# A change to a kernel

A Trainium2 kernel in raw Bass. Each change is traced through the code before it is run; then its result is given, and at the end why.

## The inputs

From the reference program:

~~~python
D_MODEL = 1024
BATCH = 1
SEQ = 256
DEPTH = 2
CHUNK = 64
Q_BLOCK = 128
N_MIXERS = 2
ATTN_HEADS = 8
ATTN_HEAD_DIM = D_MODEL // (2 * ATTN_HEADS)
ALIBI_MAX_BIAS = 8.0
MLSTM_INNER = 2 * D_MODEL
MLSTM_HEADS = 4
MLSTM_HEAD_DIM = MLSTM_INNER // MLSTM_HEADS
MLSTM_CONV = 4
QKV_BLOCK = 4
FFN_DENSE = ((8 * D_MODEL // 3 + 127) // 128) * 128
N_EXPERTS = 8
TOP_K = 2
FFN_EXPERT = 7 * D_MODEL // 2
N_ATTN_LAYERS = (DEPTH + 1) // 2
N_MLSTM_LAYERS = DEPTH // 2
NORM_EPS = 1e-6
kernel_name = 'hybrid_diffattn_mlstm_moe_trunk'
_drawn_inputs = setup_inputs
def setup_inputs(seed: int = 0) -> dict:
    key = jax.random.key(seed)
    ks = jax.random.split(key, 32)
    f32 = jnp.float32
    D, NA, NM = D_MODEL, N_ATTN_LAYERS, N_MLSTM_LAYERS
    DI, NH, DA = MLSTM_INNER, MLSTM_HEADS, ATTN_HEAD_DIM
    G = DI // QKV_BLOCK
    def nrm(k, shape, scale):
        return jax.random.normal(k, shape, f32) * scale
    b_gate = jnp.concatenate([nrm(ks[19], (NM, NH), 0.1),
                              jnp.linspace(3.0, 6.0, NH, dtype=f32)[None, :] + nrm(ks[20], (NM, NH), 0.1)], axis=-1)
    return {
        'x': nrm(ks[0], (BATCH, SEQ, D), 1.0),
        'c': nrm(ks[1], (BATCH, D), 1.0),
        'mod_w': nrm(ks[2], (DEPTH, D, 6 * D), D ** -0.5),
        'mod_b': nrm(ks[3], (DEPTH, 6 * D), 0.02),
        'norm_g': 1.0 + nrm(ks[4], (DEPTH, 4, D), 0.05),
        'attn_w_in': nrm(ks[5], (NA, D, 3 * D), D ** -0.5),
        'attn_w_out': nrm(ks[6], (NA, D, D), D ** -0.5),
        'attn_lambda': nrm(ks[7], (NA, 4, DA), 0.1),
        'attn_subln': 1.0 + nrm(ks[8], (NA, 2 * DA), 0.05),
        'ffn_w_gate': nrm(ks[9], (NA, D, FFN_DENSE), D ** -0.5),
        'ffn_w_up': nrm(ks[10], (NA, D, FFN_DENSE), D ** -0.5),
        'ffn_w_down': nrm(ks[11], (NA, FFN_DENSE, D), FFN_DENSE ** -0.5),
        'mlstm_w_in': nrm(ks[12], (NM, D, 2 * DI), D ** -0.5),
        'mlstm_conv_w': nrm(ks[13], (NM, MLSTM_CONV, DI), MLSTM_CONV ** -0.5),
        'mlstm_conv_b': nrm(ks[14], (NM, DI), 0.02),
        'mlstm_w_q': nrm(ks[15], (NM, G, QKV_BLOCK, QKV_BLOCK), QKV_BLOCK ** -0.5),
        'mlstm_w_k': nrm(ks[16], (NM, G, QKV_BLOCK, QKV_BLOCK), QKV_BLOCK ** -0.5),
        'mlstm_w_v': nrm(ks[17], (NM, G, QKV_BLOCK, QKV_BLOCK), QKV_BLOCK ** -0.5),
        'mlstm_w_gate': nrm(ks[18], (NM, 3 * DI, 2 * NH), (3 * DI) ** -0.5),
        'mlstm_b_gate': b_gate,
        'mlstm_skip': 1.0 + nrm(ks[21], (NM, DI), 0.05),
        'mlstm_norm': 1.0 + nrm(ks[22], (NM, DI), 0.05),
        'mlstm_w_out': nrm(ks[23], (NM, DI, D), DI ** -0.5),
        'moe_w_router': nrm(ks[24], (NM, D, N_EXPERTS), D ** -0.5),
        'moe_b_router': nrm(ks[25], (NM, N_EXPERTS), 0.01),
        'moe_w_gate': nrm(ks[26], (NM, N_EXPERTS, D, FFN_EXPERT), D ** -0.5),
        'moe_w_up': nrm(ks[27], (NM, N_EXPERTS, D, FFN_EXPERT), D ** -0.5),
        'moe_w_down': nrm(ks[28], (NM, N_EXPERTS, FFN_EXPERT, D), FFN_EXPERT ** -0.5),
    }
def setup_inputs(seed=0):
    import zlib
    import numpy as np
    out = dict(_drawn_inputs(seed))
    spreads = {}
    factors = {}
    for name, (base, spread) in spreads.items():
        noise = np.random.default_rng([zlib.crc32(name.encode()), seed]).standard_normal(out[name].shape)
        drawn = base * np.exp(spread * noise) if base else spread * noise
        out[name] = __import__('jax').numpy.asarray(drawn.astype(out[name].dtype))
    for name, factor in factors.items():
        out[name] = (out[name] * factor).astype(out[name].dtype)
    return out
~~~

## The kernel

This version passes the check below. Parts that the changes do not touch are left out, as marked.

~~~python
from contextlib import ExitStack
import concourse.bass as bass
from concourse import mybir
ALU = mybir.AluOpType
ACT = mybir.ActivationFunctionType
F32 = mybir.dt.float32
I32 = mybir.dt.int32
U32 = mybir.dt.uint32
AX_X = mybir.AxisListType.X
P = 128
D = 1024
KT = D // P
S = 256
TT = S // P
HEADS, HD, DA = 8, 128, 64
FF = ((8 * D // 3 + 127) // 128) * 128
FT = FF // P
INNER = 2 * D
IT = INNER // P
MH, MD = 4, 512
MK = MD // P
CONV = 4
E = 8
# ... lines 24 to 29 left out
SLOTS = 7
SLOT = 4096
WC = 512
DK = SLOT // D
UB = 4
def chunk_plan():
    up = lambda m, j, n=WC: (m, j * WC, n, "pe")
    mod = lambda layer, j: (f"mod{layer}", j * WC, WC, "dve")
    plan = [mod(0, j) for j in range(4)]
    after = {0: [4, 5], 1: [6], 2: [7, 8], 3: [9], 4: [10], 5: [11]}
    for j in range(6):
        plan += [up("attn_in", j)] + [mod(0, m) for m in after[j]]
    plan += [("attn_out", k, DK, "pe") for k in range(0, KT, DK)]
    for j in range(6):
        n = min(WC, FF - j * WC)
        plan += [up("gate", j, n), up("up", j, n), mod(1, 2 * j), mod(1, 2 * j + 1)]
    k = 0
    for n in [4, 4, 4, 4, 2, 2, 2]:
        plan.append(("down", k, n, "pe"))
        k += n
    plan += [up("mlstm_in", j) for j in range(8)]
    plan += [("mlstm_out", k, DK, "pe") for k in range(0, IT, DK)]
# ... lines 52 to 54 left out
EC = 3 * FE // WC
assert NPRE % SLOTS == 0 and EC % SLOTS == 0
PRE_USES = NPRE // SLOTS
FILLS = {}
FILLS["attn"] = 1 + KT // 2
# ... lines 60 to 67 stand in the diff
        self.n = start
    def next(self, k=1):
        self.n += k
        return self.n
def trunk(nc, a, out):
    with ExitStack() as ctx:
        def sb(name, shape, dt=F32):
            return ctx.enter_context(nc.sbuf_tensor(name, shape, dt))
        def sem(name):
            return ctx.enter_context(nc.semaphore(name))
        ring = sb("ring", [P, SLOTS, SLOT])
        x = sb("x", [P, TT, D])
        hT = sb("hT", [P, KT, S])
# ... lines 81 to 95 left out
        qkv_blocks = sb("qkv_blocks", [P, 3, IT, 4])
        w_gates = sb("w_gates", [P, 3 * IT, 2 * MH])
        b_gates = sb("b_gates", [P, 2 * MH])
        w_router = sb("w_router", [P, KT, E])
        b_router = sb("b_router", [P, E])
# ... lines 101 to 148 left out
        rows = area(3 * P, after_acc).rearrange("p (r n) -> p r n", r=3)
        qT = area(2048, after_acc + 3 * P).rearrange("p (k s) -> p k s", k=KT)
        kT = area(2048).rearrange("p (k s) -> p k s", k=KT)
# ... lines 152 to 155 left out
        oT = area(2048).rearrange("p (k s) -> p k s", k=KT)
        dist = area(384)
        lam_in = area(4 * DA).rearrange("p (i n) -> p i n", i=4)
        hid = area(FT * S, after_acc).rearrange("p (k s) -> p k s", k=FT)
        PAD = CONV - 1
        xm = area(IT * (S + PAD), 0).rearrange("p (k s) -> p k s", k=IT)
        xc = area(IT * S).rearrange("p (k s) -> p k s", k=IT)
        k_in = area(IT * S).rearrange("p (k s) -> p k s", k=IT)
        v_in = area(TT * INNER).rearrange("p (t d) -> p t d", t=TT)
        vT2 = area(2 * S).rearrange("p (b s) -> p b s", b=2)
        m_share = at[0]
# ... lines 167 to 173 stand in the diff
        hx = ye
        y_sum = area(TT * D).rearrange("p (t d) -> p t d", t=TT)
        scat = area(TT * S).rearrange("p (t s) -> p t s", t=TT)
# ... lines 177 to 179 left out
        ps = ctx.enter_context(nc.psum_tensor("ps", [P, 8, 512], F32))
        cA, cB, cC = 0, P, 2 * P
        conv_w = lambda j, t: vecs[:, cA + j * IT + t:cA + j * IT + t + 1]
# ... lines 183 to 185 left out
        c_cols = vecs[:, cB:cB + KT]
        norm_g = lambda layer, i: vecs[:, cB + 8 + (layer * 4 + i) * KT:cB + 8 + (layer * 4 + i + 1) * KT]
        subln = vecs[:, cB + 72:cB + 73]
        mod_b = vecs[:, cC:cC + 96].rearrange("p (l n) -> p l n", l=2)
# ... lines 190 to 195 stand in the diff
        freed = sem("freed")
        u_full = sem("u_full")
        u_free = sem("u_free")
# ... lines 199 to 221 left out
        silu_ready = sem("silu_ready")
# ... lines 223 to 227 left out
        logf_ln = sem("logf_ln")
        logf_ready = sem("logf_ready")
# ... lines 230 to 235 stand in the diff
        route = sem("route")
        counts_ready = sem("counts_ready")
        sel_ready = sem("sel_ready")
        scat_full = sem("scat_full")
        scat_ready = sem("scat_ready")
        ye_ready = sem("ye_ready")
# ... lines 242 to 247 stand in the diff
        def weights(matrix, first, n):
            if matrix.startswith("mod"):
                w = a["mod_w"][int(matrix[3])]
            else:
                w = {"attn_in": a["attn_w_in"], "attn_out": a["attn_w_out"], "gate": a["ffn_w_gate"],
                     "up": a["ffn_w_up"], "down": a["ffn_w_down"], "mlstm_in": a["mlstm_w_in"],
# ... lines 254 to 257 left out
        def slot_up(s, n=WC):
            return ring[:, s, 0:KT * n].rearrange("p (k n) -> p k n", n=n)
        def slot_down(s, k=DK):
            return ring[:, s, 0:k * D].rearrange("p (k n) -> p k n", n=D)
        order = {(m, f): i for i, (m, f, n, r) in enumerate(PLAN)}
        read_by = []
        n_mod = n_down = n_y = 0
        for m, f, n, r in PLAN:
            j = f // WC
            if r == "dve":
                n_mod += 1
                read_by.append((acc_ready, n_mod))
            elif m == "attn_in":
                read_by.append((u_full, FILLS["attn"] + 2 * (j + 1)))
# ... lines 272 to 278 stand in the diff
            else:
                n_down += 1
                read_by.append((pe_read, n_down))
        def wait_chunk(eng, i):
            eng.wait_ge(landed[i % SLOTS], 16 * (i // SLOTS + 1))
        def expert_chunk(sp, e, c):
            s = c % SLOTS
            n_up = 2 * (FE // WC)
            if c < n_up:
                w = a["moe_w_gate"] if c % 2 == 0 else a["moe_w_up"]
                src = w[0][e].rearrange("(k p) n -> p k n", p=P)[:, :, (c // 2) * WC:(c // 2 + 1) * WC]
                sp.dma_start(slot_up(s), src).then_inc(landed[s], 16)
            else:
                j = c - n_up
# ... lines 293 to 298 stand in the diff
                    sp.wait_ge(*read_by[i - SLOTS])
                dst = slot_down(i % SLOTS, n) if m in ("attn_out", "down", "mlstm_out") else slot_up(i % SLOTS, n)
                sp.dma_start(dst, weights(m, f, n)).then_inc(landed[i % SLOTS], 16)
            with sp.Fori(0, E) as e:
                for c in range(EC):
                    sp.wait_ge(freed, e * EC + (c + 1))
                    expert_chunk(sp, e, c)
            sp.wait_ge(x_new, 4)
            sp.dma_start(out[0].rearrange("(t p) d -> p t d", p=P), x[:]).then_inc(stored, 16)
            sp.wait_ge(stored, 16)
        def pool_program(pool):
            steps = Count()
# ... lines 311 to 323 stand in the diff
            pool.affine_select(out=tri[:], in_=tri[:], compare_op=ALU.is_ge, fill=0.0, base=0,
                               pattern=[[1, P]], channel_multiplier=-1)
# ... lines 326 to 337 left out
            pool.iota(dist[:, P:3 * P], pattern=[[1, S]], base=-P, channel_multiplier=-1,
                      allow_small_or_imprecise_dtypes=True).then_inc(consts, 1)
            def power(n, src, dst, width):
                pool.wait_ge(var_ready, n)
                pool.tensor_tensor(dst, src, exponent[:, 0:width], ALU.pow).then_inc(rstd_ready, 1)
            power(1, var, rstd, TT)
            power(2, var16, rstd16, TT * HEADS)
            for n in range(3, 7):
# ... lines 346 to 352 stand in the diff
                pool.tensor_tensor(
                    bd[:, t % 2].rearrange("p m (g o) -> p m g o", o=4),
                    qkv_blocks[:, :, t, :].unsqueeze(2).broadcast_to([P, 3, P // 4, 4]),
                    block4[:].unsqueeze(1).unsqueeze(3).broadcast_to([P, 3, P // 4, 4]),
                    ALU.mult).then_inc(bd_ready, 1)
            for h in range(MH):
# ... lines 359 to 361 left out
        def act_program(act):
            steps = Count()
# ... lines 364 to 386 stand in the diff
                else:
                    act.wait_ge(x_new, n)
# ... lines 389 to 391 left out
            def normed_x(n, powers):
                act.wait_ge(rstd_ready, powers)
                for t in range(TT):
                    ins = act.activation(xn[:, t], x[:, t], ACT.Copy, scale=rstd[:, t:t + 1])
                ins.then_inc(xn_ready, 1)
            def squares_y(n):
# ... lines 398 to 401 left out
                for i in range(4):
                    ins = act.activation(junk(i), ps[:, 4 + i], ACT.Square, accum_out=sq_sum[:, i:i + 1])
# ... lines 404 to 409 stand in the diff
            normed_x(0, 1)
            def exps(h):
# ... lines 412 to 419 left out
            def move_aT(h):
# ... lines 421 to 423 left out
                act.activation(aT[:, h % 2], ps[:, 4 + h % 2, 0:384], ACT.Copy).then_inc(aT_ready, 1)
            def move_o(h):
                act.wait_ge(o_full, h + 1)
                act.activation(o_nat[:, :, h * HD:(h + 1) * HD],
                               ps[:, 6 + h % 2, 0:S].rearrange("p (t d) -> p t d", t=TT), ACT.Copy).then_inc(o_ready, 1)
# ... lines 429 to 439 left out
            for ft in range(FT):
                act.wait_ge(u_full, u + ft + 1)
                act.activation(hid[:, ft, :], ps[:, (u + ft) % UB, 0:S], ACT.Silu).then_inc(silu_ready, 1)
# ... lines 443 to 445 left out
            for j in range(4):
                act.wait_ge(conv_ready, j + 1)
                for t in range(4 * j, 4 * j + 4):
                    ins = act.activation(xc[:, t], xc[:, t], ACT.Silu, bias=conv_b(t))
# ... lines 450 to 453 left out
            for h in range(MH):
                act.wait_ge(rmax_ready, h + 1)
                b = h % 2
# ... lines 457 to 468 stand in the diff
            act.wait_ge(route, 1)
            act.activation(rt[:, :, 3, 1], rt[:, :, 3, 0], ACT.Exp).then_inc(route, 1)
            act.wait_ge(counts_ready, 1)
            act.wait_ge(hx_ready, 2)
            act.nop().then_inc(silu_moe, 2)
            act.nop().then_inc(turn_free, 2)
# ... lines 475 to 499 stand in the diff
            act.wait_ge(y_added, 1 + E)
            for t in range(TT):
# ... lines 502 to 514 stand in the diff
                with eng.Else():
                    body(e, P // 2)
                eng.nop()
        def pe_program(pe):
            u = Count()
            reads = Count()
            def bank():
                n = u.next()
                if n > UB:
                    pe.wait_ge(u_free, n - UB)
                return ps[:, (n - 1) % UB]
            def chunk(m, f, n=WC):
# ... lines 527 to 529 left out
            def mod_sum(layer, j, n):
                pe.wait_ge(acc_ready, n + 1)
                dst = ps[:, 7 if (layer == 1 or j < 4) else 6]
# ... lines 533 to 539 left out
            def transposes(src):
                for i in range(KT // 2):
# ... lines 542 to 546 left out
                    ins.then_inc(u_full, 1)
            def broadcast_gate(diagonals):
                pe.wait_ge(diag_ready, diagonals)
                for i in range(2):
                    b = bank()
                    pe.matmul(b, ones[:], scratch[:, i * 512:(i + 1) * 512], start=True, stop=True).then_inc(u_full, 1)
# ... lines 553 to 571 left out
            pe.wait_ge(consts, 1)
            pe.wait_ge(rows_loaded, 16 * 8)
# ... lines 574 to 576 left out
            ins.then_inc(u_full, 1)
# ... lines 578 to 582 left out
            pe.wait_ge(u_free, u.n)
            after = {0: [4, 5], 1: [6], 2: [7, 8], 3: [9], 4: [10], 5: [11]}
            for j in range(6):
                i = chunk("attn_in", j * WC)
                w = slot_up(i % SLOTS)
                for g in range(2):
# ... lines 589 to 595 left out
                    ins.then_inc(u_full, 1)
# ... lines 597 to 603 left out
            pe.wait_ge(u_free, u.n)
            pe.wait_ge(t_free, 2)
            def scores(h):
                for c in range(2):
# ... lines 608 to 610 left out
                    pe.matmul(b[:, P:3 * P], qT[r, h, P:2 * P], kT[r, h, :], start=True, stop=True).then_inc(u_full, 1)
# ... lines 612 to 637 left out
            pe.wait_ge(u_free, u.n)
# ... lines 639 to 641 left out
            pe.wait_ge(u_free, u.n)
            assert u.n == FILLS["ffn"], u.n
            pe.wait_ge(t_free, 3)
            for j in range(6):
                n = min(WC, FF - j * WC)
                ig, iu = chunk("gate", j * WC), chunk("up", j * WC)
                wg, wu = slot_up(ig % SLOTS, n), slot_up(iu % SLOTS, n)
                for c in range(n // P):
# ... lines 650 to 652 left out
                    ins.then_inc(u_full, 1)
# ... lines 654 to 661 left out
            pe.wait_ge(u_free, u.n - 2)
            first = 0
            chunks = []
            for n in [4, 4, 4, 4, 2, 2, 2]:
                chunks.append((first, n))
# ... lines 667 to 669 left out
            pe.wait_ge(u_free, u.n)
            def mlstm_in(j):
                i = chunk("mlstm_in", j * WC)
                w = slot_up(i % SLOTS)
                for g in range(2):
                    b = bank()
                    for c in range(2):
                        ins = up_tile(b[:, c * S:(c + 1) * S], w, 2 * g + c)
                    ins.then_inc(u_full, 1)
            for j in range(4):
                mlstm_in(j)
# ... lines 681 to 687 stand in the diff
                    for m, src in enumerate((xm[:, t, PAD:PAD + S], k_in[:, t], vT2[:, t % 2])):
                        ins = pe.matmul(ps[:, 4 + tt, 0:2 * MH], src[:, r], w_gates[:, m * IT + t, :],
                                        start=(t == 0 and m == 0), stop=(t == IT - 1 and m == 2))
                ins.then_inc(gates_full, 1)
            for t in range(IT):
# ... lines 693 to 695 left out
                xt = xm[:, t, PAD:PAD + S]
# ... lines 697 to 699 left out
                pe.matmul(b[:, S + P:2 * S], xt[:, P:S], blocks[:, 2], start=True, stop=True).then_inc(u_full, 1)
                b = bank()
                pe.matmul(b[:, 0:S], blocks[:, 0], xc[:, t], start=True, stop=True)
                pe.matmul(b[:, S:2 * S], blocks[:, 1], xc[:, t], start=True, stop=True).then_inc(u_full, 1)
# ... lines 704 to 709 left out
            pe.matmul(ps[:, 6, MH:2 * MH], tri[:], logf[:, 1], start=False, stop=True).then_inc(cum_full, 1)
# ... lines 711 to 713 left out
            def m_scores(h):
# ... lines 715 to 721 left out
                ins.then_inc(u_full, 1)
            def m_values(h, scored):
                w, wT = head_weights(h)
                pe.wait_ge(u_free, scored)
# ... lines 726 to 728 left out
                ins.then_inc(u_full, 1)
                pe.wait_ge(u_free, u.n)
                c = slice(h * MD, (h + 1) * MD)
                pe.matmul(ps[:, 6], wT[:, 0:P], v_in[:, 0, c], start=True, stop=True)
                pe.matmul(ps[:, 7], wT[:, P:2 * P], v_in[:, 0, c], start=True, stop=False)
                pe.matmul(ps[:, 7], wT[:, 2 * P:3 * P], v_in[:, 1, c], start=False, stop=True).then_inc(num_full, 1)
            def m_turn(h):
                pe.wait_ge(hh_ready, h + 1)
                for g in range(2):
                    b = bank()
                    for c in range(2):
                        for t in range(TT):
                            k = MK * h + 2 * g + c
                            ins = pe.transpose(b[:, c * S + t * P:c * S + (t + 1) * P], v_in[:, t, k * P:(k + 1) * P], ident[:])
                    ins.then_inc(u_full, 1)
# ... lines 744 to 758 stand in the diff
            pe.wait_ge(t_free, 6)
            for t in range(TT):
                for k in range(KT):
                    ins = pe.matmul(ps[:, 4 + t, 0:E], hT[:, k, t * P:(t + 1) * P], w_router[:, k, :],
                                    start=(k == 0), stop=(k == KT - 1))
# ... lines 764 to 767 left out
            pe.matmul(b[:, 0:E], tri_strict[:], chosen(0), start=True, stop=True)
            pe.matmul(b[:, E:2 * E], ones[:], chosen(0), start=True, stop=False)
            pe.matmul(b[:, E:2 * E], tri_strict[:], chosen(1), start=False, stop=True)
            pe.matmul(b[:, 2 * E:3 * E], ones[:], chosen(0), start=True, stop=False)
            pe.matmul(b[:, 2 * E:3 * E], ones[:], chosen(1), start=False, stop=True).then_inc(logits_full, 1)
            broadcast_gate(6)
            assert u.n == FILLS["moe"], u.n
            def expert(e, width):
                tiles, sw = shape_of(width)
# ... lines 777 to 781 left out
                for st in range(tiles):
                    for t in range(TT):
                        ins = pe.transpose(ps[:, 4, st * S + t * P:st * S + (t + 1) * P],
                                           selw[:, t, st * P:(st + 1) * P], ident[:])
                ins.then_inc(scat_full, 1)
                for i in range(KT // 2):
# ... lines 788 to 794 left out
                def step(n):
                    j, st = n // tiles, n % tiles
                    arrived(2 * j)
                    arrived(2 * j + 1)
                    if n >= 2:
# ... lines 800 to 809 stand in the diff
                    pe.wait_ge(hx_ready, step_count(e, n, tiles))
                    if n >= 2:
                        pe.wait_ge(turn_free, step_count(e, n - 2, tiles))
                    elif n == 0:
                        pe.wait_ge(scat_ready, e + 1)
                    for c in range(4):
                        ins = pe.transpose(ps[:, 6 + n % 2, c * P:(c + 1) * P], hx[:, n % 2, c * P:(c + 1) * P], ident[:])
                        if c == 0 and chunks_read:
                            ins.then_inc(freed, chunks_read)
                    ins.then_inc(turn_full, 2 // tiles)
                for n in range(EJ * tiles + 1):
                    if n < EJ * tiles:
                        step(n)
                    if n:
                        last_tile = n < EJ * tiles and n % tiles == tiles - 1
                        turn(n - 1, (4 if tiles == 1 and n == 1 else 2) if last_tile else 0)
# ... lines 826 to 847 stand in the diff
            pe.nop().then_inc(turn_full, 2)
            pe.wait_ge(counts_ready, 1)
            with pe.Fori(0, E) as e:
                by_width(pe, e, expert)
        def dve_program(dve):
# ... lines 853 to 860 left out
            def full():
                n = u.next()
                dve.wait_ge(u_full, n)
                return ps[:, (n - 1) % UB]
# ... lines 865 to 878 left out
            def emptied(ins):
                return ins.then_inc(u_free, 1)
            def variance(src, n_sums, sq):
                dve.wait_ge(sq_ready, sq)
                if n_sums == 2:
                    link(dve.tensor_tensor(var, sq_sum[:, 0:4:2], sq_sum[:, 1:4:2], ALU.add))
                    src = var
                dve.tensor_scalar(var, src, 1.0 / D, EPS, ALU.mult, ALU.add).then_inc(var_ready, 1)
# ... lines 887 to 900 left out
            def gate_rows():
                for i in range(2):
                    emptied(dve.tensor_copy(gate_bc[:, i * 512:(i + 1) * 512], full()))
                dve.wait_ge(u_free, u.n)
# ... lines 905 to 916 left out
                dve.tensor_tensor(x[:, t], x[:, t], scratch, ALU.add).then_inc(x_new, 1)
                xs.next()
# ... lines 919 to 925 stand in the diff
            link(dve.scalar_tensor_tensor(out=dist, in0=dist, scalar=-1.0, in1=dist, op0=ALU.mult, op1=ALU.max))
            dve.memset(dist[0:CHUNK, CHUNK:P], BIG)
# ... lines 928 to 938 left out
            dve.tensor_tensor(modc[:, 0, 0:16], ps[:, 7, 0:16], mod_b[:, 0, 0:16], ALU.add).then_inc(t_free, 1)
            dve.wait_ge(t_free, 1)
            link(dve.scalar_tensor_tensor(out=mul_c[:, 0], in0=modc[:, 0, 8:16], scalar=1.0, in1=norm_g(0, 0),
# ... lines 942 to 960 left out
            dve.tensor_tensor(modc[:, 0, 16:48], ps[:, 6, 16:48], mod_b[:, 0, 16:48], ALU.add).then_inc(t_free, 1)
# ... lines 962 to 967 left out
            def logits(h):
# ... lines 969 to 975 left out
                dve.wait_ge(u_free, u.n)
# ... lines 977 to 1008 left out
            dve.tensor_tensor(o16, o16, rstd16.unsqueeze(2).broadcast_to([P, TT * HEADS, HD]), ALU.mult).then_inc(on_ready, 1)
# ... lines 1010 to 1016 left out
            for j in range(6):
                n = min(WC, FF - j * WC)
                for c in range(n // P):
                    ft = 4 * j + c
                    b = full()
                    dve.wait_ge(silu_ready, ft + 1)
# ... lines 1023 to 1029 left out
            dve.tensor_tensor(modc[:, 1], ps[:, 7, 0:48], mod_b[:, 1], ALU.add).then_inc(t_free, 1)
# ... lines 1031 to 1040 left out
            dve.wait_ge(consts, 2)
            for j in range(4):
                for g in range(2):
                    t0 = 4 * j + 2 * g
                    emptied(dve.tensor_copy(xm[:, t0:t0 + 2, PAD:PAD + S], full().rearrange("p (k s) -> p k s", k=2)))
                dve.wait_ge(u_free, u.n)
# ... lines 1047 to 1066 left out
            dve.wait_ge(gates_full, IT)
# ... lines 1068 to 1098 left out
            def weigh(h):
# ... lines 1100 to 1108 left out
                dve.wait_ge(u_free, u.n)
# ... lines 1110 to 1115 left out
            def outputs(h):
# ... lines 1117 to 1121 left out
                for t in range(TT):
                    ins = dve.bn_stats(bn6[:, t], v_in[:, t, c])
# ... lines 1124 to 1129 left out
                for t in range(TT):
                    ins = dve.tensor_scalar(v_in[:, t, c], v_in[:, t, c], mean_var[:, t, 0:1], rstd[:, t:t + 1],
                                            ALU.subtract, ALU.mult)
                ins.then_inc(hh_ready, 1)
            def turned_outputs(h):
                for g in range(2):
                    b = full()
                    for c in range(2):
                        t = MK * h + 2 * g + c
# ... lines 1139 to 1157 stand in the diff
            add_output(lambda t, c: ps[:, 4 + 2 * t + c])
            variance(sq_sum[:, 0:2], 1, 7)
# ... lines 1160 to 1163 left out
            for t in range(TT):
                ins = dve.tensor_tensor(logit[:, t], ps[:, 4 + t, 0:E], b_router[:], ALU.add)
# ... lines 1166 to 1192 left out
            dve.tensor_copy(counts[:], ps[:, 6, 2 * E:3 * E]).then_inc(counts_ready, 1)
            for t in range(TT):
                ins = dve.tensor_copy(per_e[:, :, t], ps[:, 6, t * E:(t + 1) * E])
# ... lines 1196 to 1199 left out
            dve.memset(ye, 0.0).then_inc(hx_ready, 2)
            dve.wait_ge(counts_ready, 1)
            assert u.n == FILLS["moe"], u.n
            def expert(e, width):
                tiles, sw = shape_of(width)
# ... lines 1205 to 1211 stand in the diff
                                            ALU.is_equal, ALU.mult)
                ins.then_inc(sel_ready, 1)
                for i in range(KT // 2):
                    dve.wait_ge(gather_full, e * (KT // 2) + (i + 1))
                    for j in range(2):
                        k = 2 * i + j
# ... lines 1218 to 1227 stand in the diff
                for t in range(TT):
                    for c in range(2):
                        r = slice(c * 512, (c + 1) * 512)
                        ins = dve.tensor_tensor(y_sum[:, t, r], y_sum[:, t, r], ps[:, 4 + 2 * t + c], ALU.add)
                ins.then_inc(y_added, 1)
            with dve.Fori(0, E) as e:
# ... lines 1234 to 1236 left out
        silu_moe = sem("silu_moe")
# ... lines 1238 to 1242 left out
        turn_free = sem("turn_free")
# ... lines 1244 to 1278 left out
~~~

## The check

Each version is built for the chip and then run in the instruction-level simulator with its race detector on. The run must end, and the outputs must be finite and agree with the reference within bounds. A version can fail by a data race, a semaphore race, a deadlock, NaN or inf, wrong values, a read of memory that it has not written, or a refusal by the build. The simulator fills memory that was never written with NaN and refuses most reads of bytes that still belong to an earlier tile.

## Change 1, to the kernel above

~~~diff
--- before.py
+++ after.py
@@ -60,8 +60,10 @@
 FILLS["ffn"] = FILLS["attn"] + 12 + 2 * HEADS + 2 + KT // 2 + KT // 2
 FILLS["x_m"] = FILLS["ffn"] + FT + 2 + KT // 2
 FILLS["qkv"] = FILLS["x_m"] + 8
-FILLS["z"] = FILLS["qkv"] + 2 * IT + 4 * MH
-FILLS["moe"] = FILLS["z"] + IT // 2 + 2 + KT // 2 + 2
+FILLS["cell"] = FILLS["qkv"] + 2 * IT
+FILLS["moe"] = FILLS["cell"] + 6 * MH + 2 + KT // 2 + 2
+def fills_after_z(h):
+    return FILLS["cell"] + (6 * h - 2 if h else 0) + 3
 EJ = FE // WC
 class Count:
     def __init__(self, start=0):
@@ -167,7 +169,6 @@
         bd = area(2 * 3 * P, m_share).rearrange("p (b m o) -> p b m o", b=2, m=3)
         dw = area(2 * 384, m_share).rearrange("p (b n) -> p b n", b=2)
         diag_m = area(512, m_share)
-        zs = v_in[:, 0, 0:1024].rearrange("p (b k s) -> p b k s", b=2, k=2)
         xg = area(KT * S, 2048).rearrange("p (k s) -> p k s", k=KT)
         eh = area(ET * S).rearrange("p (k s) -> p k s", k=ET)
         ye = area(TT * D).rearrange("p (t d) -> p t d", t=TT)
@@ -190,6 +191,8 @@
         consts = sem("consts")
         x_loaded = sem("x_loaded")
         rows_loaded = sem("rows_loaded")
+        rows_clear = sem("rows_clear")
+        lam_loaded = sem("lam_loaded")
         small_loaded = sem("small_loaded")
         landed = [sem(f"landed{s}") for s in range(SLOTS)]
         pe_read = sem("pe_read")
@@ -230,6 +233,7 @@
         cum_full = sem("cum_full")
         rmax_ready = sem("rmax_ready")
         dw_ready = sem("dw_ready")
+        m_out_ready = sem("m_out_ready")
         num_full = sem("num_full")
         hh_ready = sem("hh_ready")
         logits_full = sem("logits_full")
@@ -242,6 +246,8 @@
         spread = sem("spread")
         y_added = sem("y_added")
         stored = sem("stored")
+        def z_in(h):
+            return xm[:, MK * h:MK * (h + 1), PAD:PAD + S]
         def head_weights(h):
             k = k_in[:, MK * h:MK * (h + 1), :].rearrange("p k s -> p (k s)")
             return k[:, 0:384], k[:, 384:768]
@@ -272,7 +278,7 @@
             elif m in ("gate", "up"):
                 read_by.append((u_full, FILLS["ffn"] + min(4 * (j + 1), FT)))
             elif m == "mlstm_in":
-                read_by.append((u_full, (FILLS["x_m"] if j < 4 else FILLS["z"]) + 2 * (j % 4 + 1)))
+                read_by.append((u_full, FILLS["x_m"] + 2 * (j + 1) if j < 4 else fills_after_z(j - 4)))
             elif f + n == {"attn_out": KT, "down": FT, "mlstm_out": IT}[m]:
                 n_y += 1
                 read_by.append((y_full, n_y))
@@ -293,6 +299,16 @@
                 src = a["moe_w_down"][0][e].rearrange("(k p) n -> p k n", p=P)[:, j * DK:(j + 1) * DK, :]
                 sp.dma_start(slot_down(s), src).then_inc(landed[s], 16)
         def sp_program(sp):
+            sp.wait_ge(rows_clear, 1)
+            cw = a["mlstm_conv_w"][0]
+            sp.dma_start(rows[0:64, 0, :], cw.rearrange("j (t p) -> (j t) p", p=P)).then_inc(rows_loaded, 16)
+            sp.dma_start(rows[64:80, 0, :], a["mlstm_conv_b"][0].rearrange("(t p) -> t p", p=P)).then_inc(rows_loaded, 16)
+            sp.dma_start(rows[80:96, 0, :], a["mlstm_skip"][0].rearrange("(t p) -> t p", p=P)).then_inc(rows_loaded, 16)
+            sp.dma_start(rows[96:112, 0, :], a["mlstm_norm"][0].rearrange("(t p) -> t p", p=P)).then_inc(rows_loaded, 16)
+            sp.dma_start(rows[0:8, 1, :], a["c"][0].rearrange("(t p) -> t p", p=P)).then_inc(rows_loaded, 16)
+            sp.dma_start(rows[8:72, 1, :], a["norm_g"].rearrange("l i (t p) -> (l i t) p", p=P)).then_inc(rows_loaded, 16)
+            sp.dma_start(rows[72:73, 1, :], a["attn_subln"]).then_inc(rows_loaded, 16)
+            sp.dma_start(rows[0:96, 2, :], a["mod_b"].rearrange("l (t p) -> (l t) p", p=P)).then_inc(rows_loaded, 16)
             sp.dma_start(x[:], a["x"][0].rearrange("(t p) d -> p t d", p=P)).then_inc(x_loaded, 16)
             for i, (m, f, n, r) in enumerate(PLAN):
                 if i >= SLOTS:
@@ -311,13 +327,13 @@
             def link(ins):
                 ins.then_inc(pstep, 1)
                 pool.wait_ge(pstep, steps.next())
+            pool.memset(rows, 0.0).then_inc(rows_clear, 1)
             pool.memset(exponent, -0.5)
             pool.memset(ones[:], 1.0)
             pool.memset(ident[:], 0.0)
             pool.memset(tri[:], 1.0)
             pool.memset(tri_strict[:], 1.0)
             pool.memset(causal[:], 0.0)
-            pool.memset(rows, 0.0)
             link(pool.memset(block4[:], 1.0))
             pool.affine_select(out=ident[:], in_=ident[:], compare_op=ALU.not_equal, fill=1.0, base=0,
                                pattern=[[-1, P]], channel_multiplier=1)
@@ -346,7 +362,7 @@
                 power(n, var, rstd, TT)
             pool.wait_ge(u_free, FILLS["x_m"])
             pool.memset(xm[:, :, 0:PAD], 0.0).then_inc(consts, 1)
-            pool.wait_ge(small_loaded, 16 * 8)
+            pool.wait_ge(small_loaded, 16 * 7)
             for t in range(IT):
                 if t >= 2:
                     pool.wait_ge(gates_full, t - 1)
@@ -364,23 +380,7 @@
             def link(ins):
                 ins.then_inc(astep, 1)
                 act.wait_ge(astep, steps.next())
-            act.dma_start(lam_in[:], a["attn_lambda"][0].unsqueeze(0).broadcast_to([P, 4, DA])).then_inc(small_loaded, 16)
-            act.wait_ge(consts, 1)
-            cw = a["mlstm_conv_w"][0]
-            act.dma_start(rows[0:64, 0, :], cw.rearrange("j (t p) -> (j t) p", p=P)).then_inc(rows_loaded, 16)
-            act.dma_start(rows[64:80, 0, :], a["mlstm_conv_b"][0].rearrange("(t p) -> t p", p=P)).then_inc(rows_loaded, 16)
-            act.dma_start(rows[80:96, 0, :], a["mlstm_skip"][0].rearrange("(t p) -> t p", p=P)).then_inc(rows_loaded, 16)
-            act.dma_start(rows[96:112, 0, :], a["mlstm_norm"][0].rearrange("(t p) -> t p", p=P)).then_inc(rows_loaded, 16)
-            act.dma_start(rows[0:8, 1, :], a["c"][0].rearrange("(t p) -> t p", p=P)).then_inc(rows_loaded, 16)
-            act.dma_start(rows[8:72, 1, :], a["norm_g"].rearrange("l i (t p) -> (l i t) p", p=P)).then_inc(rows_loaded, 16)
-            act.dma_start(rows[72:73, 1, :], a["attn_subln"]).then_inc(rows_loaded, 16)
-            act.dma_start(rows[0:96, 2, :], a["mod_b"].rearrange("l (t p) -> (l t) p", p=P)).then_inc(rows_loaded, 16)
-            for m, name in enumerate(("mlstm_w_q", "mlstm_w_k", "mlstm_w_v")):
-                act.dma_start(qkv_blocks[:, m], a[name][0].rearrange("(t g) i o -> (g i) t o", g=P // 4)).then_inc(small_loaded, 16)
-            act.dma_start(w_gates[:], a["mlstm_w_gate"][0].rearrange("(k p) n -> p k n", p=P)).then_inc(small_loaded, 16)
-            act.dma_start(b_gates[:], a["mlstm_b_gate"].broadcast_to([P, 2 * MH])).then_inc(small_loaded, 16)
-            act.dma_start(w_router[:], a["moe_w_router"][0].rearrange("(k p) n -> p k n", p=P)).then_inc(small_loaded, 16)
-            act.dma_start(b_router[:], a["moe_b_router"].broadcast_to([P, E])).then_inc(small_loaded, 16)
+            act.dma_start(lam_in[:], a["attn_lambda"][0].unsqueeze(0).broadcast_to([P, 4, DA])).then_inc(lam_loaded, 16)
             def squares_x(n):
                 if n == 0:
                     act.wait_ge(x_loaded, 16)
@@ -404,6 +404,12 @@
                 ins.then_inc(sq_ready, 1)
             act.wait_ge(u_free, 1)
             act.activation(cond[:], c_cols, ACT.Silu).then_inc(cond_ready, 1)
+            for m, name in enumerate(("mlstm_w_q", "mlstm_w_k", "mlstm_w_v")):
+                act.dma_start(qkv_blocks[:, m], a[name][0].rearrange("(t g) i o -> (g i) t o", g=P // 4)).then_inc(small_loaded, 16)
+            act.dma_start(w_gates[:], a["mlstm_w_gate"][0].rearrange("(k p) n -> p k n", p=P)).then_inc(small_loaded, 16)
+            act.dma_start(b_gates[:], a["mlstm_b_gate"].broadcast_to([P, 2 * MH])).then_inc(small_loaded, 16)
+            act.dma_start(w_router[:], a["moe_w_router"][0].rearrange("(k p) n -> p k n", p=P)).then_inc(small_loaded, 16)
+            act.dma_start(b_router[:], a["moe_b_router"].broadcast_to([P, E])).then_inc(small_loaded, 16)
             act.wait_ge(lam_ready, 1)
             act.activation(lam_e, lam_s, ACT.Exp).then_inc(lam_ready, 1)
             squares_x(0)
@@ -457,12 +463,9 @@
                 act.activation(e_m, m_sum, ACT.Exp, scale=-1.0)
                 act.activation(dw[:, b, 0:P], dw[:, b, 0:P], ACT.Exp, bias=neg_m[:, 0:1])
                 act.activation(dw[:, b, P:3 * P], dw[:, b, P:3 * P], ACT.Exp, bias=neg_m[:, 1:2]).then_inc(dw_ready, 1)
-            u = FILLS["z"]
-            for i in range(IT // 2):
-                act.wait_ge(u_full, u + i + 1)
-                if i >= 2:
-                    act.wait_ge(u_free, u + i - 1)
-                act.activation(zs[:, i % 2].rearrange("p k s -> p (k s)"), ps[:, (u + i) % UB], ACT.Silu).then_inc(silu_ready, 1)
+            for h in range(MH):
+                act.wait_ge(u_free, fills_after_z(h))
+                act.activation(z_in(h), z_in(h), ACT.Silu).then_inc(silu_ready, 1)
             squares_y(3)
             squares_x(3)
             normed_x(3, 12)
@@ -475,25 +478,28 @@
             def expert(e, width):
                 tiles, sw = shape_of(width)
                 act.wait_ge(scat_full, e + 1)
-                act.activation(scat[0:sw, 0:tiles, :],
-                               ps[0:sw, 4, 0:tiles * S].rearrange("p (t s) -> p t s", t=tiles), ACT.Copy).then_inc(scat_ready, 1)
+                act.activation(scat[:, 0:tiles, :],
+                               ps[:, 4, 0:tiles * S].rearrange("p (t s) -> p t s", t=tiles), ACT.Copy).then_inc(scat_ready, 1)
                 for n in range(EJ * tiles + 1):
                     if n < EJ * tiles:
                         act.wait_ge(step_full, step_count(e, n, tiles))
                         if n >= 2:
                             act.wait_ge(turn_full, step_count(e, n - 2, tiles))
-                        act.activation(hx[0:sw, n % 2, 0:WC], ps[0:sw, 2 * (n % 2)], ACT.Silu).then_inc(silu_moe, 2 // tiles)
+                        r = slice(0, sw[n % tiles])
+                        act.activation(hx[r, n % 2, 0:WC], ps[r, 2 * (n % 2)], ACT.Silu).then_inc(silu_moe, 2 // tiles)
                     if n:
                         m = n - 1
                         act.wait_ge(turn_full, step_count(e, m, tiles))
-                        act.activation(eh[:, 4 * (m // tiles):4 * (m // tiles) + 4, (m % tiles) * P:(m % tiles) * P + sw],
-                                       ps[:, 6 + m % 2].rearrange("p (c s) -> p c s", c=4)[:, :, 0:sw],
+                        j, st = m // tiles, m % tiles
+                        act.activation(eh[:, 4 * j:4 * j + 4, st * P:st * P + sw[st]],
+                                       ps[:, 6 + m % 2].rearrange("p (c s) -> p c s", c=4)[:, :, 0:sw[st]],
                                        ACT.Copy).then_inc(turn_free, 2 // tiles)
                 act.wait_ge(freed, e * EC + (SLOTS + EC))
                 for st in range(tiles):
                     for n in range(2):
-                        src = ps[P // 2:P, 5] if width < P and n else ps[0:sw, 4 + 2 * st + n]
-                        ins = act.activation(ye[0:sw, st, n * 512:(n + 1) * 512], src, ACT.Copy)
+                        r = second_half(sw[st]) if n else slice(0, sw[st])
+                        src = ps[r, 4 + 2 * st + n]
+                        ins = act.activation(ye[0:sw[st], st, n * 512:(n + 1) * 512], src, ACT.Copy)
                 ins.then_inc(ye_ready, 1)
             with act.Fori(0, E) as e:
                 by_width(act, e, expert)
@@ -502,13 +508,19 @@
                 ins = act.activation(xn[:, t], y_sum[:, t], ACT.Square, accum_out=sq_sum[:, t:t + 1])
             ins.then_inc(sq_ready, 1)
         def shape_of(width):
-            return (width + P - 1) // P, min(width, P)
+            return (width + P - 1) // P, [min(width - t, P) for t in range(0, width, P)]
+        def second_half(sw):
+            return slice(P // 2, P) if sw < P else slice(0, P)
         def step_count(e, n, tiles):
             return e * (2 * EJ) + (2 + (n + 1) * (2 // tiles))
         def by_width(eng, e, body):
             n = eng.value_load(counts[0:1, bass.ds(e, 1)], min_val=0, max_val=S)
             with eng.If(n > P):
-                body(e, S)
+                with eng.If(n > P + P // 2):
+                    body(e, S)
+                with eng.Else():
+                    body(e, P + P // 2)
+                eng.nop()
             with eng.Else():
                 with eng.If(n > P // 2):
                     body(e, P)
@@ -681,7 +693,7 @@
             def gate_products(t):
                 pe.wait_ge(u_free, FILLS["qkv"] + 2 * (t + 1))
                 if t == 0:
-                    pe.wait_ge(small_loaded, 16 * 8)
+                    pe.wait_ge(small_loaded, 16 * 7)
                     pe.wait_ge(t_free, 5)
                 for tt in range(TT):
                     r = slice(tt * P, (tt + 1) * P)
@@ -744,15 +756,13 @@
             for h in range(MH):
                 m_scores(h)
                 scored = u.n
+                mlstm_in(4 + h)
                 if h:
                     m_turn(h - 1)
                 m_values(h, scored)
             m_turn(MH - 1)
-            assert u.n == FILLS["z"], u.n
-            for j in range(4, 8):
-                mlstm_in(j)
             broadcast_gate(5)
-            pe.wait_ge(u_free, u.n - 2)
+            pe.wait_ge(m_out_ready, MH)
             project("mlstm_out", [(k, DK) for k in range(0, IT, DK)], xc, 5)
             transposes_x(3)
             pe.wait_ge(u_free, u.n)
@@ -800,10 +810,10 @@
                         pe.wait_ge(hx_ready, step_count(e, n - 2, tiles))
                     wg, wu = slot_up((2 * j) % SLOTS), slot_up((2 * j + 1) % SLOTS)
                     b = 2 * (n % 2)
-                    low = slice(P // 2, P) if width < P else slice(0, P)
+                    low = second_half(sw[st])
                     for k in range(KT):
-                        x_k = xg[:, k, st * P:st * P + sw]
-                        pe.matmul(ps[0:sw, b], x_k, wg[:, k, :], start=(k == 0), stop=(k == KT - 1))
+                        x_k = xg[:, k, st * P:st * P + sw[st]]
+                        pe.matmul(ps[0:sw[st], b], x_k, wg[:, k, :], start=(k == 0), stop=(k == KT - 1))
                         ins = pe.matmul(ps[low, b + 1], x_k, wu[:, k, :], start=(k == 0), stop=(k == KT - 1))
                     ins.then_inc(step_full, 2 // tiles)
                 def turn(n, chunks_read):
@@ -826,22 +836,22 @@
                 for j in range(ET // DK):
                     c = 2 * EJ + j
                     arrived(c)
-                    pe.wait_ge(turn_free, step_count(e, EJ * tiles - 1, tiles) if j == 0 else step_count(e, EJ * tiles - 1, tiles))
+                    pe.wait_ge(turn_free, step_count(e, EJ * tiles - 1, tiles))
                     w = slot_down(c % SLOTS)
-                    for k in range(DK):
-                        ft = DK * j + k
-                        for st in range(tiles):
+                    for st in range(tiles):
+                        for k in range(DK):
+                            ft = DK * j + k
                             for n in range(2):
-                                dst = ps[P // 2:P, 5] if width < P and n else ps[0:sw, 4 + 2 * st + n]
-                                ins = pe.matmul(dst, eh[:, ft, st * P:st * P + sw],
+                                r = second_half(sw[st]) if n else slice(0, sw[st])
+                                ins = pe.matmul(ps[r, 4 + 2 * st + n], eh[:, ft, st * P:st * P + sw[st]],
                                                 w[:, k, n * 512:(n + 1) * 512], start=(ft == 0), stop=(ft == ET - 1))
                     ins.then_inc(freed, 1)
                 pe.wait_ge(ye_ready, e + 1)
                 for t in range(TT):
                     for n in range(2):
                         for st in range(tiles):
-                            ins = pe.matmul(ps[:, 4 + 2 * t + n], scat[0:sw, st, t * P:(t + 1) * P],
-                                            ye[0:sw, st, n * 512:(n + 1) * 512], start=(st == 0), stop=(st == tiles - 1))
+                            ins = pe.matmul(ps[:, 4 + 2 * t + n], scat[0:sw[st], st, t * P:(t + 1) * P],
+                                            ye[0:sw[st], st, n * 512:(n + 1) * 512], start=(st == 0), stop=(st == tiles - 1))
                 ins.then_inc(spread, 1)
             pe.wait_ge(u_free, u.n)
             pe.nop().then_inc(step_full, 2)
@@ -919,7 +929,7 @@
             b = full()
             emptied(dve.tensor_copy(vecs[:], b[:, 0:3 * P]))
             dve.wait_ge(u_free, 1)
-            dve.wait_ge(small_loaded, 16 * 8)
+            dve.wait_ge(lam_loaded, 16)
             link(dve.tensor_tensor(lam_in[:, 0:4:2], lam_in[:, 0:4:2], lam_in[:, 1:4:2], ALU.mult))
             dve.tensor_reduce(lam_s, lam_in[:, 0:4:2], AX_X, ALU.add).then_inc(lam_ready, 1)
             dve.wait_ge(consts, 1)
@@ -1139,19 +1149,21 @@
                         ins = dve.scalar_tensor_tensor(out=xc[:, t], in0=b[:, c * S:(c + 1) * S], scalar=norm_m(t),
                                                        in1=xc[:, t], op0=ALU.mult, op1=ALU.add)
                     emptied(ins)
+                dve.wait_ge(u_free, u.n)
+                dve.wait_ge(silu_ready, FT + h + 1)
+                dve.tensor_tensor(xc[:, MK * h:MK * (h + 1)], xc[:, MK * h:MK * (h + 1)], z_in(h), ALU.mult)\
+                    .then_inc(m_out_ready, 1)
             for h in range(MH):
                 exponents(h)
                 weigh(h)
+                for g in range(2):
+                    t0 = MK * h + 2 * g
+                    emptied(dve.tensor_copy(xm[:, t0:t0 + 2, PAD:PAD + S], full().rearrange("p (k s) -> p k s", k=2)))
                 if h:
                     turned_outputs(h - 1)
                 turned_weights(h)
                 outputs(h)
             turned_outputs(MH - 1)
-            dve.wait_ge(u_free, u.n)
-            for i in range(IT // 2):
-                b = full()
-                dve.wait_ge(silu_ready, FT + i + 1)
-                emptied(dve.tensor_tensor(xc[:, 2 * i:2 * i + 2], xc[:, 2 * i:2 * i + 2], zs[:, i % 2], ALU.mult))
             gate_diagonals(2)
             gate_rows()
             variance(None, 2, 6)
@@ -1205,7 +1217,7 @@
                 dve.tensor_copy(cur[:], per_e[:, bass.ds(e, 1), :].rearrange("p a n -> p (a n)")).then_inc(cur_ready, 1)
                 dve.wait_ge(cur_ready, e + 1)
                 for t in range(TT):
-                    n = max(width, P)
+                    n = tiles * P
                     dve.tensor_scalar(sel[:, t, 0:n], slot_iota[:, 0:n], cur[:, t:t + 1], cur[:, 2 + t:3 + t],
                                       ALU.is_equal, ALU.mult)
                     ins = dve.tensor_scalar(selw[:, t, 0:n], slot_iota[:, 0:n], cur[:, t:t + 1], cur[:, 4 + t:5 + t],
@@ -1218,10 +1230,10 @@
                         ins = dve.tensor_scalar(xg[:, k, 0:width], ps[:, i, j * S:j * S + width], mul_c[:, 3, k:k + 1],
                                                 modc[:, 1, 24 + k:25 + k], ALU.mult, ALU.add)
                 ins.then_inc(xg_ready, 1)
-                up = slice(P // 2, P) if width < P else slice(0, P)
                 for n in range(EJ * tiles):
+                    r, up = slice(0, sw[n % tiles]), second_half(sw[n % tiles])
                     dve.wait_ge(silu_moe, step_count(e, n, tiles))
-                    dve.tensor_tensor(hx[0:sw, n % 2, 0:WC], hx[0:sw, n % 2, 0:WC], ps[up, 2 * (n % 2) + 1],
+                    dve.tensor_tensor(hx[r, n % 2, 0:WC], hx[r, n % 2, 0:WC], ps[up, 2 * (n % 2) + 1],
                                       ALU.mult).then_inc(hx_ready, 2 // tiles)
                 dve.wait_ge(y_added, e + 1)
                 dve.wait_ge(spread, e + 1)
~~~

### Trace

1. Hunks in diff order.
 - FILLS: "z" is replaced by "cell", "moe" is restated, and `fills_after_z` is new.
 - `zs` (in `v_in`) is removed.
 - New semaphores: `rows_clear`, `lam_loaded`, `m_out_ready`. New view `z_in(h)` over `xm`.
 - `read_by` for mlstm_in chunks 4..7.
 - SP takes the eight `rows` DMAs. Pool moves the `rows` memset first. `small_loaded` thresholds go from 8 to 7 DMAs.
 - ACT drops those DMAs and issues the seven small ones after `cond`.
 - ACT's z SiLU loop now works on `z_in(h)` in place.
 - ACT, PE and DVE expert code: `sw` becomes a list, and a width of 192 is added.
 - PE: `mlstm_in(4 + h)` goes into the head loop, and a wait on `m_out_ready` is added.
 - DVE: z copies per head, and the gating multiply moves into `turned_outputs`.

2. Fill counts. Per head the PE fills 1 (scores), 2 (`mlstm_in`), 2 (`m_turn(h - 1)`, only if h) and 1 (values). Head 0 makes 4, and each later head makes 6. Before head h the count is 6h-2, plus 3 after z: h=0 gives cell+3, h=1 gives cell+7, h=3 gives cell+19. That matches `fills_after_z`. The end is 22+2 = 24 = 6*MH. The old sum from qkv was 32+16+8+2+4+2 = 64, and the new one is 32+24+2+4+2 = 64. The `FILLS["moe"]` assertion keeps its value.

3. Does DVE drain the banks in PE's order? DVE runs `weigh(h)` (1), two z copies, `turned_outputs(h-1)` (2), then `turned_weights`/`outputs`. That is scores, z, z, turn, turn, values, the PE's order. This suspicion closes.

4. Rows loading. Pool runs `pool.memset(rows, 0.0).then_inc(rows_clear, 1)`, SP waits for 1 before its eight DMAs, and PE waits `rows_loaded, 16 * 8`. Eight increments of 16 give 128. Closed by those lines.

5. Small loads. Seven DMAs remain on `small_loaded`: 3 for q/k/v, then w_gates, b_gates, w_router and b_router, so 112 = 16*7. `lam_in` has its own semaphore, awaited by DVE at 16 just before its first printed use. DVE no longer waits on `small_loaded` itself, yet it later reads `b_router`. PE waits `small_loaded, 16 * 7` at t == 0 before its `gates_full` increments, and DVE waits `gates_full, IT`, so the order carries through PE.

6. Does writing z into `xm` collide with readers? The readers are PE's gate products, v blocks and scores (whose fill DVE drains before the z copies), and DVE's convolution. `dve.wait_ge(gates_full, IT)` precedes the head loop. The v matmuls on `xt` end in `u_full` fills of the qkv phase, whose counts lie below the first z fill that DVE awaits, and the Trainium skill states that matmuls start and complete in program order. No overlap shows.

7. ACT's SiLU for head h: `act.wait_ge(u_free, fills_after_z(h))` follows the DVE copy's increment, so the input is there. For h=0 it needs cell+3, met by one release for scores and two z copies. The data side is sound.

8. Where does that SiLU sit in ACT's stream? The preceding loop is `for h in range(MH): act.wait_ge(rmax_ready, h + 1)`, ending in `.then_inc(dw_ready, 1)`. The new `for h in range(MH):` stands at the same indentation, after it. ACT's order is therefore: wait rmax 1, exps 0; wait rmax 2, exps 1; wait rmax 3, exps 2; wait rmax 4, exps 3; only then SiLU of z_in(0). The Trainium skill's PSUM page calls the ScalarE queue strict FIFO, so a later SiLU cannot pass a blocked wait.

9. What does DVE need in the meantime? `turned_outputs(h)` now contains `dve.wait_ge(silu_ready, FT + h + 1)`. The old code awaited FT+1 for the first z SiLU, so the count before z is FT, and nothing but the z loop lifts it to FT+1.
 - Trip h=0: `exponents(0)`, `weigh(0)`, two copies, `turned_weights(0)`, `outputs(0)`.
 - Trip h=1: `exponents(1)`, `weigh(1)`, two copies, then `turned_outputs(0)`, which waits for silu_ready FT+1.
 - `exponents(2)` comes only at trip h=2.

10. Could `rmax_ready` reach 3 and 4 before that wait? The increment itself is in left-out lines. The printed ones settle it in practice: ACT rewrites `dw[:, b]` in place with `b = h % 2` after `rmax_ready` reaches h+1, so head 2's block needs buffer 0 after head 0 has been weighed, and it is filled per head by DVE's `exponents(h)`. At trip 1 only `exponents(0)` and `exponents(1)` have run, so `rmax_ready` stands at 2. ACT waits for 3.

11. The cycle: DVE in `turned_outputs(0)` waits for ACT's first z SiLU; ACT waits for `rmax_ready` 3 from `exponents(2)`, which is behind DVE's own wait. PE cannot break it: after `m_turn(0)`, `m_values(1, ...)` reaches `pe.wait_ge(u_free, u.n)`, which DVE's later drains must meet. The old code had the SiLU wait after `turned_outputs(MH - 1)`, when all four exponents were done, so this wait is new in its place.

12. Remaining places. `xc` for the output projection is guarded by `m_out_ready, MH`, one increment per head. For width 192, `shape_of` gives tiles 2 and sw [128, 64]; `second_half(64)` is 64:128, a start on a quadrant boundary; the down banks 4+2*st+n are 4..7, one group per bank and half, so swapping the st and k loops keeps each accumulation intact. `n = tiles * P` gives 256 columns, so the transposes are covered, and `scat` is copied over all 128 partitions from a fully written bank. `step_count` uses 2 // 2 = 1 per step, as at width 256. The nested `If` keeps an `Else` directly after each `If`.

13. Weighing: the counts, loads and expert shapes hold. The ACT–DVE cycle of steps 8 to 11 occurs on every schedule, since both streams are in order, and it is met at the second head before any output. No earlier race appears in the printed lines. The forecast is a deadlock.

Verdict before the run: it deadlocks (chance of passing: 4 in 100).

### Result

The version deadlocked.

~~~text
DeadlockException: Deadlock detected!
simulate(): machine quiescent with 70 timeline(s) still parked — deadlock:
  core 0 I-2587: parked on SemWait { wait: SyncWait { sync_type: semaphore, id: 116, ant_name: Some("u_free"), wait_mode: sem_ge_imm, wait_value: Some(121), wait_reg: None }, receive_overhead_ns: 29 }
  core 0 I-402: parked on SemWait { wait: SyncWait { sync_type: semaphore, id: 125, ant_name: Some("var_ready"), wait_mode: sem_ge_imm, wait_value: Some(8), wait_reg: None }, receive_overhead_ns: 35 }
[cut]
~~~

## Trying a fix

Steps 8 to 11 found it. `u_free` 121 is 111 + 10: PE's last wait in `m_values(1, ...)`. `var_ready` 8 is likely Pool's, for head 1. The cut message hides DVE and ACT. Each SiLU must follow its own head's `dw_ready`.

~~~diff
--- before.py
+++ after.py
@@ -464,5 +464,4 @@
                 act.activation(dw[:, b, 0:P], dw[:, b, 0:P], ACT.Exp, bias=neg_m[:, 0:1])
                 act.activation(dw[:, b, P:3 * P], dw[:, b, P:3 * P], ACT.Exp, bias=neg_m[:, 1:2]).then_inc(dw_ready, 1)
-            for h in range(MH):
                 act.wait_ge(u_free, fills_after_z(h))
                 act.activation(z_in(h), z_in(h), ACT.Silu).then_inc(silu_ready, 1)
~~~

ACT now runs SiLU of head h directly after raising `dw_ready` for h. It needs only `weigh(h)` and the z copies, and `turned_outputs(h)` comes a trip later, so no cycle remains. The totals of `silu_ready`, `u_free` and `m_out_ready` are unchanged, and no space is added. A second fault in the unreached expert code at width 192, or in left-out lines, is the main risk; steps 6 and 12 make it small. Chance of passing: 85 in 100.

The patched version passed the check.

The run confirms that ACT's z SiLU inside the per-head loop removes the deadlock and that no other fault shows in the simulator; the patched version was not run on a chip. It cures the fault, keeps the whole change and adds no wait. The forecast's link from `dw_ready` to `weigh(h)` rests on left-out lines. Whether any expert ran at width 192 is not shown.

## Why change 1 failed

The rule is the strict FIFO order of the ScalarE and VectorE queues, from the Trainium skill's PSUM page: a wait that stands first in a queue holds back the signal behind it.

Before the change, DVE's z wait followed `turned_outputs(MH - 1)`, when all four `exponents(h)` had run, so ACT's separate z loop could be reached. A chip would hang too, its queues being in order; this was not run.

The trace in hindsight. The trace's forecast of a deadlock was right, and steps 8 to 11 decided it. Recounted: `fills_after_z` gives 114, 118, 124 and 130, and both sums from qkv give 64. Step 10 rested on left-out lines for where `rmax_ready` is raised; the run of the patched version bears it out, since moving the SiLU into that loop was enough. The patched version keeps the lines on rows loading, `small_loaded` and `m_out_ready` unchanged, and its run in the simulator shows no fault in them.

To carry over. When a wait moves from after a per-head loop into it, check that, on the engine which signals it, no wait that stands before that signal needs work which the moved wait now holds back.
